# A change to a kernel

A Trainium2 kernel in Tile for eight cores. Each change is traced through the code before it is run; then its result is given, and at the end why.

## The inputs

From the reference program:

~~~python
D_MODEL = 2048
BATCH = 1
SEQ = 256
DEPTH = 2
N_MIXERS = 2
N_CONV_LAYERS = (DEPTH + 1) // 2
N_SB_LAYERS = DEPTH // 2
N_HEADS = 16
HEAD_DIM = D_MODEL // N_HEADS
CONV_WIDTH = 31
FFN_CONV_WIDTH = 3
D_FF = 5632
BLOCK_Q = 128
RMS_EPS = 1e-6
LN_EPS = 1e-5
kernel_name = "hybrid_conformer_stickbreaking_convffn_adaln"
_drawn_inputs = setup_float32
def setup_float32(seed: int = 0) -> dict:
    key = jax.random.key(0)
    ks = jax.random.split(key, 24)
    D, F = D_MODEL, D_FF
    nrm = jax.random.normal
    f32 = jnp.float32
    return {
        'x': nrm(ks[0], (BATCH, SEQ, D), f32),
        'c': nrm(ks[1], (BATCH, D), f32),
        'mix_norm_g': 1.0 + 0.01 * nrm(ks[2], (DEPTH, D), f32),
        'mix_mod_w': nrm(ks[3], (DEPTH, D, 3 * D), f32) * (0.5 * D ** -0.5),
        'mix_mod_b': 0.01 * nrm(ks[4], (DEPTH, 3 * D), f32),
        'cv_pw1_w': nrm(ks[5], (N_CONV_LAYERS, D, 2 * D), f32) * D ** -0.5,
        'cv_pw1_b': 0.01 * nrm(ks[6], (N_CONV_LAYERS, 2 * D), f32),
        'cv_dw_w': nrm(ks[7], (N_CONV_LAYERS, CONV_WIDTH, D), f32) * CONV_WIDTH ** -0.5,
        'cv_dw_b': 0.01 * nrm(ks[8], (N_CONV_LAYERS, D), f32),
        'cv_ln_g': 1.0 + 0.01 * nrm(ks[9], (N_CONV_LAYERS, D), f32),
        'cv_ln_b': 0.01 * nrm(ks[10], (N_CONV_LAYERS, D), f32),
        'cv_pw2_w': nrm(ks[11], (N_CONV_LAYERS, D, D), f32) * D ** -0.5,
        'cv_pw2_b': 0.01 * nrm(ks[12], (N_CONV_LAYERS, D), f32),
        'sb_qkv_w': nrm(ks[13], (N_SB_LAYERS, D, 3 * D), f32) * D ** -0.5,
        'sb_o_w': nrm(ks[14], (N_SB_LAYERS, D, D), f32) * D ** -0.5,
        'ffn_norm_g': 1.0 + 0.01 * nrm(ks[15], (DEPTH, D), f32),
        'ffn_mod_w': nrm(ks[16], (DEPTH, D, 3 * D), f32) * (0.5 * D ** -0.5),
        'ffn_mod_b': 0.01 * nrm(ks[17], (DEPTH, 3 * D), f32),
        'ffn_up_w': nrm(ks[18], (DEPTH, D, 2 * F), f32) * D ** -0.5,
        'ffn_dw_w': nrm(ks[19], (DEPTH, FFN_CONV_WIDTH, 2 * F), f32) * FFN_CONV_WIDTH ** -0.5,
        'ffn_dw_b': 0.01 * nrm(ks[20], (DEPTH, 2 * F), f32),
        'ffn_down_w': nrm(ks[21], (DEPTH, F, D), f32) * F ** -0.5,
        'final_norm_g': 1.0 + 0.01 * nrm(ks[22], (D,), f32),
    }
def setup_float32(seed=0):
    import zlib
    import numpy as np
    out = dict(_drawn_inputs(seed))
    spreads = {}
    factors = {'mix_norm_g': 8.0,
     'mix_mod_b': 5.209,
     'cv_pw1_b': 8.0,
     'cv_dw_b': 8.0,
     'cv_ln_g': 8.0,
     'cv_ln_b': 21.606,
     'cv_pw2_b': 8.0,
     'ffn_norm_g': 8.0,
     'ffn_mod_b': 5.09,
     'ffn_dw_b': 8.0,
     'final_norm_g': 32.481}
    for name, (base, spread) in spreads.items():
        noise = np.random.default_rng([zlib.crc32(name.encode()), seed]).standard_normal(out[name].shape)
        drawn = base * np.exp(spread * noise) if base else spread * noise
        out[name] = __import__('jax').numpy.asarray(drawn.astype(out[name].dtype))
    for name, factor in factors.items():
        out[name] = (out[name] * factor).astype(out[name].dtype)
    return out
def setup_inputs():
    return {k: jnp.asarray(v).astype(jnp.bfloat16) for k, v in setup_float32(0).items()}
~~~

## The kernel

This version passes the check below. Parts that the changes do not touch are left out, as marked.

~~~python
import math
import ml_dtypes
import numpy as np
from concourse import bass, mybir
BF = mybir.dt.bfloat16
F32 = mybir.dt.float32
AF = mybir.ActivationFunctionType
OP = mybir.AluOpType
AX = mybir.AxisListType
ALL = [list(range(8))]
D = 2048
RMS_EPS = 1e-6
# ... lines 13 to 42 left out
        tc.manual_schedule(engines={eng.PE, eng.DVE, eng.Activation, eng.Pool, eng.SP}),
    ):
        Kernel(tc, nc, ins, out, cp, wp, ap, tp, pp).run()
class Kernel:
    def __init__(self, tc, nc, ins, out, cp, wp, ap, tp, pp):
        self.tc, self.nc, self.ins, self.out = tc, nc, ins, out
        self.cp, self.wp, self.ap, self.tp, self.pp = cp, wp, ap, tp, pp
        self.wd, self.wbytes, self.wlast = [], 0, None
    def mm(self):
        return self.pp.tile([128, 512], F32, name="mm", tag="mm", bufs=4)
    def cv(self):
        return self.pp.tile([128, 512], F32, name="cv", tag="cv", bufs=2)
    def ms(self):
        return self.pp.tile([128, 512], F32, name="ms", tag="ms", bufs=2)
    def junk(self, n):
        p = self.cv()
        for _ in range(n):
            self.nc.tensor.matmul(p[:, 0:128], self.eyeb, self.eyeb, start=True, stop=True)
    def wdma(self, dst, src):
        ins = self.nc.sync.dma_start(out=dst, in_=src).ins
        size = 2
        for d in dst.shape:
            size *= d
        self.wbytes += size
        while len(self.wd) > 1 and self.wd[0][1] <= self.wbytes - WINDOW:
            self.wlast = self.wd.pop(0)[0]
        if self.wlast is not None:
            self.tc.add_manual_dep(
                ins,
                self.wlast.name,
                mybir.DependencyInfo(mybir.DependencyClass.Sync, mybir.DependencyReason.DATA),
# ... lines 74 to 86 stand in the diff
        self.setup()
        evs = []
        evs = [self.ap.tile([128, 8, ZW // 2], F32, name=f"evz{h}") for h in range(2)]
        self.evz = [evs, evs]
        self.evv = [self.ap.tile([128, 8, 256], BF, name=f"evv{h}") for h in range(2)]
# ... lines 92 to 103 left out
    def gather(self, dst, src, a2a=False, cols=None):
        dst = dst if cols is None else dst[:, :, 0:cols]
        s = self.cc.sems[self.nsem]
        self.nsem += 1
        if a2a:
            inc = self.cc.remote_dma_broadcast_einops(dst[:], src, remote_sem=s, rearrange="R p S f -> S p R f")
        else:
            inc = self.cc.remote_dma_broadcast_einops(dst[:], src, remote_sem=s, repeat="R p f -> S p R f")
        self.cc.wait_inc(s, inc, acquire=[dst[:]])
    def setup(self):
        nc, ins, cp = self.nc, self.ins, self.cp
# ... lines 115 to 117 left out
        self.pid = nc.sync.partition_id()
# ... lines 119 to 123 left out
        cstb = cp.tile([128, 3, 128], BF, name="cst_sb")
        a = nc.scalar
        a.dma_start(out=cstb[:], in_=cst[:].rearrange("p (a b) -> p a b", a=3))
        self.x_in = cp.tile([128, 2, 256], BF, name="x_in")
        a.dma_start(out=self.x_in[:], in_=ins["x"][0].rearrange("(h p) c -> p h c", p=128))
        G1 = cp.tile([10, 256], BF, name="G1")
        G2 = cp.tile([31, 256], BF, name="G2")
        G3 = cp.tile([13, 256], BF, name="G3")
        S3 = self.ap.tile([8, 2, 704], BF, name="S3", tag="rsend", bufs=2)
        g = nc.gpsimd
        mb = lambda n, p: ins[n].rearrange("l (j c) -> l j c", c=2048)[:, :, bass.ds(p * 256, 256)]
        a.dma_start(out=G2[:, :], in_=ins["cv_dw_w"][0])
        a.dma_start(out=G1[8:10, :], in_=ins["mix_norm_g"][:, :])
        g.dma_start(out=G1[0:6, :], in_=mb("mix_mod_b", gpid))
        g.dma_start(out=G1[6:8, :], in_=ins["cv_pw1_b"][0].rearrange("(j c) -> j c", c=2048)[:, bass.ds(gpid * 256, 256)])
        gv = lambda n: ins[n].rearrange("r (g c) -> r g c", g=2)[:, :, bass.ds(gpid * 704, 704)]
        g.dma_start(
            out=S3[0:6, :, :],
            in_=ins["ffn_dw_w"].rearrange("l k (g c) -> (l k) g c", g=2)[:, :, bass.ds(gpid * 704, 704)],
        )
# ... lines 144 to 159 stand in the diff
        nc.tensor.transpose(p[:, 0:16], S1[:], self.eyeb[0:16, 0:16])
        nc.scalar.activation(self.sc[:], p[:, 0:16], AF.Silu)
        f = cp.tile([128, 2, 128], F32, name="cst_f")
        nc.vector.tensor_copy(f[:], cstb[:, 0:2, :])
        self.eye, self.tri = f[:, 0, :], f[:, 1, :]
        self.oneb = cp.tile([128, 1], BF, name="oneb")
        nc.vector.memset(self.oneb[:], 1.0)
        self.ones = cp.tile([128, 128], F32, name="ones")
        nc.vector.memset(self.ones[:], 1.0)
        self.dn = [self.wp.tile([128, 6, 1024], BF, name=f"dn{q}") for q in range(2)]
        self.act = self.ap.tile([128, 6, 256], BF, name="act")
        for t in (*self.dn, self.act):
            nc.gpsimd.memset(t[64:128, 5, :], 0.0)
        self.xs = cp.tile([128, 2, 256], F32, name="xs")
        for h in range(2):
            p = self.pp.tile([128, 256], BF, name="trp", tag="ms", bufs=2)
            for t in range(2):
                nc.tensor.transpose(p[:, t * 128 : t * 128 + 128], self.x_in[:, h, t * 128 : t * 128 + 128], self.eyeb)
            nc.vector.tensor_copy(self.xs[:, :, h * 128 : h * 128 + 128], p[:].rearrange("p (t f) -> p t f", t=2))
        self.V1 = cp.tile([128, 2, 10], F32, name="V1")
        self.V2 = cp.tile([128, 2, 31], F32, name="V2")
# ... lines 181 to 187 stand in the diff
        self.wsum = cp.tile([128, 2, 11], F32, name="wsum")
    def rows(self, G, n, V, scale):
        p = self.pp.tile([128, 2, 64], BF, name="trp", tag="ms", bufs=2)
        for t in range(2):
            self.nc.tensor.transpose(p[:, t, 0:n], G[:, t * 128 : t * 128 + 128], self.eyeb[0:n, 0:n])
        self.nc.vector.tensor_scalar(out=V[:], in0=p[:, :, 0:n], scalar1=scale, scalar2=None, op0=OP.mult)
    def diag(self, out, col, e):
        if e == 0:
            self.nc.vector.tensor_scalar(out=out, in0=self.eyeb, scalar1=col, scalar2=None, op0=OP.mult)
        elif e == 1:
            self.nc.scalar.activation(out, self.eyeb, AF.Copy, scale=col)
        else:
            self.nc.gpsimd.tensor_scalar(out=out, in0=self.eyeb, scalar1=col, scalar2=None, op0=OP.mult)
    def make_dg31(self, lo, hi, engines):
        for n, i in enumerate(range(lo, hi)):
            self.diag(self.dg31[:, i, :], self.V2[:, i // 31, i % 31 : i % 31 + 1], engines[n % len(engines)])
    def load_v3(self):
        nc = self.nc
        S3 = self.S3
        comb = self.cp.tile([8, 2, 64], BF, name="comb")
        nc.vector.tensor_copy(comb[:], S3[:, :, 256:320])
        p = self.pp.tile([128, 11, 8], BF, name="trp", tag="ms", bufs=2)
        for m in range(11):
            pair, gv = divmod(m, 2)
            c = pair * 128 if pair < 2 else 320 + (pair - 2) * 128
            src = comb[:].rearrange("r g c -> r (g c)") if m == 10 else S3[:, gv, c : c + 128]
            nc.tensor.transpose(p[:, m, :], src, self.eyeb[0:8, 0:8])
        nc.vector.tensor_copy(self.V3[:], p[:])
        for l in range(2):
# ... lines 217 to 235 stand in the diff
        for j in parts:
            w = self.mod_w.pop((s, j))
            for t in range(2):
                c = j * 2 + t
                for k in range(16):
# ... lines 241 to 243 left out
        V, b0 = (self.V1, 3 * (s // 2)) if s % 2 == 0 else (self.V, 3 * (s // 2))
        lo, hi = min(parts), max(parts) + 1
        m = self.cp.tile([128, 6], F32, name=f"mod{s}_{lo}")
        nc.vector.tensor_tensor(
            out=m[:, lo * 2 : hi * 2].rearrange("p (j t) -> p j t", t=2),
            in0=p[:, lo * 2 : hi * 2].rearrange("p (j t) -> p j t", t=2),
            in1=V[:, :, b0 + lo : b0 + hi].rearrange("p t j -> p j t"),
            op=OP.add,
        )
        return m
    def mod_A(self, s, m):
        g = self.V1[:, :, 8 + s // 2] if s % 2 == 0 else self.V[:, :, 6 + s // 2]
        A = self.cp.tile([128, 2], F32, name=f"A{s}")
        self.nc.vector.scalar_tensor_tensor(
# ... lines 258 to 278 stand in the diff
        self.nc.vector.tensor_scalar(
            out=payf[:, 130:131], in0=p[:, 0:1], scalar1=1.0 / D, scalar2=RMS_EPS / 8, op0=OP.mult, op1=OP.add
        )
    def rsqrt(self, x, side=None):
        v = self.nc.vector
        y = self.tp.tile([128, 3], F32, name="rsy")
        t = self.tp.tile([128, 3], F32, name="rst")
        xh = self.tp.tile([128, 1], F32, name="rsx")
# ... lines 287 to 290 left out
        v.tensor_scalar(out=xh[:], in0=x[:], scalar1=0.5, scalar2=None, op0=OP.mult)
        v.tensor_scalar(
            out=y[:, 0:1].bitcast(I32), in0=t[:, 0:1].bitcast(I32), scalar1=-1, scalar2=0x5F3759DF, op0=OP.mult, op1=OP.add
        )
        for i in range(2):
            yi, ti = y[:, i : i + 1], t[:, i + 1 : i + 2]
            v.scalar_tensor_tensor(out=ti, in0=yi, scalar=xh[:], in1=yi, op0=OP.mult, op1=OP.mult)
            if i == 0 and side:
                side()
            v.scalar_tensor_tensor(out=y[:, i + 1 : i + 2], in0=ti, scalar=1.5, in1=yi, op0=OP.subtract, op1=OP.mult)
        return y[:, 2:3]
    def rstd_a(self, s, h):
        ss = self.tp.tile([128, 1], F32, name="ss")
        self.nc.vector.tensor_reduce(out=ss[:], in_=self.evz[s % 2][h][:, :, 130], axis=AX.X, op=OP.add)
        return self.rsqrt(ss)
    def rstd_b(self, y):
        nc = self.nc
        p = self.ms()
        nc.tensor.matmul(p[:, 0:128], y.to_broadcast([128, 128]), self.eye, start=True, stop=True)
        r = self.ap.tile([128, 128], F32, name="rbc", tag="rbc", bufs=3)
        nc.scalar.copy(r[:], p[:, 0:128])
        return r
    def proj(self, s, h, lhs):
        p = self.mm()
        n = 129 if h == 0 else 128
        ev = self.evz[s % 2][h][:].bitcast(BF)
        for k in range(16):
            r, t = divmod(k, 2)
# ... lines 319 to 333 stand in the diff
        self.ffn(1)
    def load_pw1(self):
        w = self.ins["cv_pw1_w"][0]
        self.pw1 = [self.load_cols(w, self.pid * 256 + 2048 * j) for j in range(2)]
    def conformer(self):
        nc = self.nc
        self.load_up(0)
        self.load_down(0)
        self.load_mod(1, (2,))
        self.load_mod(2, (1, 0, 2))
        w = self.ins["sb_qkv_w"][0]
        self.qkv = [self.load_cols(w, self.pid * 256 + 2048 * j) for j in range(3)]
        self.ow = self.load_cols(self.ins["sb_o_w"][0])
        self.load_mod(3, (1, 0))
        gp = self.ap.tile([128, 2, 286], BF, name="gp")
# ... lines 349 to 401 stand in the diff
        if h == 0:
            nc.vector.tensor_tensor(out=bv, in0=pv[:, 128:129], in1=self.V1[:, t, 6:7], op=OP.add)
            nc.vector.tensor_scalar(
                out=bg, in0=pg[:, 128:129], scalar1=self.V1[:, t, 7:8], scalar2=0.5, op0=OP.add, op1=OP.mult
            )
        vt = self.tp.tile([128, 128], F32, name="vt")
        gt = self.tp.tile([128, 128], F32, name="gt")
        nc.vector.tensor_tensor(out=gt[:], in0=pg[:, 0:128], in1=r[:], op=OP.mult)
        nc.scalar.activation(gt[:], gt[:], AF.Tanh, bias=bg, scale=0.5)
        nc.vector.tensor_tensor(out=vt[:], in0=pv[:, 0:128], in1=r[:], op=OP.mult)
        nc.scalar.activation(vt[:], vt[:], AF.Identity, bias=bv)
        nc.vector.scalar_tensor_tensor(
            out=gp[:, t, 30 + h * 128 : 158 + h * 128], in0=gt[:], scalar=1.0, in1=vt[:], op0=OP.add, op1=OP.mult
        )
    def conv_tile(self, h, t, gp):
        nc = self.nc
        p = self.cv()
        for k in range(31):
            nc.tensor.matmul(
                p[:, 0:128],
                self.dg31[:, t * 31 + k, :],
                gp[:, t, h * 128 + k : h * 128 + k + 128],
# ... lines 424 to 435 stand in the diff
        for i in range(2):
            for t in range(2):
                nc.tensor.matmul(p[:, i : i + 1], self.vb[:, i, t, :], self.oneb[:], start=t == 0, stop=t == 1)
        st = self.tp.tile([128, 3], F32, name="lnst")
# ... lines 440 to 446 stand in the diff
        nc.vector.tensor_reduce(out=st[:, 0:3], in_=self.evs[h][:].rearrange("p r c -> p c r"), axis=AX.X, op=OP.add)
        p = self.ms()
        bc = lambda i: p[:, i * 128 : i * 128 + 128].unsqueeze(1).to_broadcast([128, 2, 128])
        nc.tensor.matmul(p[:, 0:128], st[:, 0:1].to_broadcast([128, 128]), self.eye, start=True, stop=True)
        nc.vector.scalar_tensor_tensor(
            out=st[:, 3:4], in0=st[:, 0:1], scalar=st[:, 2:3], in1=st[:, 1:2], op0=OP.mult, op1=OP.add
# ... lines 453 to 458 stand in the diff
            nc.vector.tensor_tensor(out=v[:, t, :], in0=v[:, t, :], in1=p[:, 128:256], op=OP.mult)
            nc.scalar.activation(
                pay[:, t, :], v[:, t, :], AF.Silu, scale=self.V[:, t, 10:11], bias=self.V[:, t, 11:12]
            )
        self.gather(self.evv[h], pay[:].rearrange("p t f -> p (t f)"))
    def colproj(self, w, h, mg):
        nc = self.nc
        for t in range(2):
            p = self.mm()
            for k in range(16):
                r, tt = divmod(k, 2)
                nc.tensor.matmul(
                    p[:, 0:128],
                    w[:, k, t * 128 : t * 128 + 128],
                    self.evv[h][:, r, tt * 128 : tt * 128 + 128],
                    start=k == 0,
                    stop=k == 15,
                )
            x = self.xs[:, t, h * 128 : h * 128 + 128]
            nc.vector.scalar_tensor_tensor(
                out=x, in0=p[:, 0:128], scalar=mg[:, 4 + t : 5 + t], in1=x, op0=OP.mult, op1=OP.add
            )
    def load_up(self, l):
        w = self.ins["ffn_up_w"][l]
        self.up = [self.wp.tile([128, 16, n], BF, name=f"up{q}", tag=f"up{q}") for q, n in enumerate((768, 640))]
        for q, parts in enumerate((((0, 320), (5888, 448)), ((320, 384), (5632, 256)))):
            o = 0
            for c0, n in parts:
                self.load_k(self.up[q][:, :, o : o + n], w[:, bass.ds(self.pid * 704 + c0, n)], 4 if n < 320 else 2)
                o += n
    def load_down(self, l):
# ... lines 490 to 511 stand in the diff
        def evac(m, h, p):
            if h == 0:
                nc.scalar.activation(u[:, m, 0:2], p[:, 128:129].to_broadcast([128, 2]), AF.Copy, scale=-1.0)
                nc.scalar.activation(
                    C[:, m : m + 1],
                    p[:, 128:129],
                    AF.Identity,
                    scale=self.wsum[:, l, m : m + 1],
# ... lines 520 to 556 stand in the diff
                def job(m=m):
                    q, c = where[m]
                    p = self.proj(s, h, lambda k: up[q][:, k, c : c + 128])
# ... lines 560 to 582 stand in the diff
                if not send:
                    send.append(self.ap.tile([128, 8, 256], BF, name="rsend", tag="rsend", bufs=2))
                p = self.mm()
                for i, k in enumerate((0, 1, 5, 2, 3, 4)):
                    nc.tensor.matmul(
                        p[:, 0:128],
                        dn[M // 8][:, k, (M % 8) * 128 : (M % 8) * 128 + 128],
# ... lines 590 to 596 left out
                else:
                    nc.scalar.copy(o, p[:, 0:128])
# ... lines 599 to 601 left out
        st = {}
        def gate():
            st["g"] = self.mod(s, (2,))
        def resid(h):
            p = self.ms()
            for r in range(8):
                nc.tensor.matmul(p[:, 0:256], self.eyeb, self.evr[h][:, r, :], start=r == 0, stop=r == 7)
            for t in range(2):
                x = self.xs[:, t, h * 128 : h * 128 + 128]
                nc.vector.scalar_tensor_tensor(
                    out=x,
                    in0=p[:, t * 128 : t * 128 + 128],
                    scalar=st["g"][:, 4 + t : 5 + t],
                    in1=x,
# ... lines 616 to 626 stand in the diff
                self.A2 = self.mod_A(2, self.m2)
            def gate2():
                self.mg2 = self.mod(2, (2,))
# ... lines 630 to 666 stand in the diff
        def tile(h, m):
            w = self.qkv[m // 2]
            return self.proj(2, h, lambda k: w[:, k, (m % 2) * 128 : (m % 2) * 128 + 128])
        def evac(h, m, p):
            if h == 0:
                nc.scalar.copy(bias[:, m : m + 1], p[:, 128:129])
            tmp = self.tp.tile([128, 128], F32, name="qt")
            nc.vector.tensor_tensor(out=tmp[:], in0=p[:, 0:128], in1=st["r", h][:], op=OP.mult)
            nc.scalar.activation(T[:, m, h * 128 : h * 128 + 128], tmp[:], AF.Identity, bias=bias[:, m : m + 1])
        def vtr(h):
            p = self.pp.tile([128, 256], BF, name="trp", tag="ms", bufs=2)
            for hd in range(2):
                nc.tensor.transpose(p[:, hd * 128 : hd * 128 + 128], T[:, 4 + hd, h * 128 : h * 128 + 128], self.eyeb)
# ... lines 680 to 716 left out
        def stick(h):
            nb = h + 1
            z, sp = st["ze", h]
            sps = self.mm()
            a = self.tp.tile([128, 512], BF, name="a", bufs=2)
            for b in reversed(range(nb)):
                d = slice(b * 256, b * 256 + 256)
                nc.tensor.matmul(sps[:, d], self.tri, sp[:, d], start=True, stop=b == nb - 1)
                if b < nb - 1:
                    nc.tensor.matmul(sps[:, d], self.ones[:], sp[:, 256:512], start=False, stop=True)
                nc.vector.tensor_tensor(out=z[:, d], in0=z[:, d], in1=sps[:, d], op=OP.subtract)
                nc.scalar.activation(a[:, d], z[:, d], AF.Exp)
            st["a", h] = a
        def mix(h):
            nb = h + 1
            a = st["a", h]
            op = self.cv()
            for hd in range(2):
                for b in range(nb):
                    c = (b * 2 + hd) * 128
                    nc.tensor.matmul(
                        op[:, hd * 128 : hd * 128 + 128], vtok[:, b, hd, :], a[:, c : c + 128], start=b == 0, stop=b == nb - 1
                    )
            pay = self.ap.tile([128, 256], BF, name="payv", tag="payv", bufs=2)
            nc.vector.tensor_copy(pay[:], op[:, 0:256])
            self.gather(self.evv[h], pay[:])
        y = self.rstd_a(2, 0)
        ps = [tile(0, 0), tile(0, 1)]
        st["r", 0] = self.rstd_b(y)
        for m in range(2):
# ... lines 747 to 780 stand in the diff
        sq = self.tp.tile([128, 2, 128], BF, name="sq")
        xg = self.tp.tile([128, 2, 128], BF, name="xg")
        p = self.ms()
        pt = self.pp.tile([128, 256], BF, name="trp2", tag="cv", bufs=2)
        pay = self.ap.tile([128, 256], BF, name="payv", tag="payv", bufs=2)
        for t in range(2):
            nc.scalar.activation(sq[:, t, :], xs[:, t, :], AF.Square)
            nc.tensor.matmul(p[:, 0:1], sq[:, t, :], self.oneb[:], start=t == 0, stop=t == 1)
            nc.vector.tensor_scalar(
                out=xg[:, t, :], in0=xs[:, t, :], scalar1=self.V[:, t, 8:9], scalar2=None, op0=OP.mult
            )
        st = self.tp.tile([128, 1], F32, name="fss")
        nc.vector.tensor_scalar(
            out=st[:], in0=p[:, 0:1], scalar1=1.0 / D, scalar2=RMS_EPS / 8, op0=OP.mult, op1=OP.add
        )
        self.gather(self.evf[h], st[:])
        for t in range(2):
            nc.tensor.transpose(pt[:, t * 128 : t * 128 + 128], xg[:, t, :], self.eyeb)
        nc.scalar.copy(pay[:], pt[:])
        self.gather(self.evz[0][h], pay[:].bitcast(F32), cols=128)
    def final(self, h):
        nc = self.nc
        ss = self.tp.tile([128, 1], F32, name="ss")
        nc.vector.tensor_reduce(out=ss[:], in_=self.evf[h][:, :, 0], axis=AX.X, op=OP.add)
        ss = self.rsqrt(ss)
        ev = self.evz[0][h][:, :, 0:128].bitcast(BF)
        o = self.ap.tile([128, 8, 256], BF, name=f"o{h}", tag="rsend", bufs=2)
        for i in range(4):
            d = slice(i * 2, i * 2 + 2)
            if i % 2:
                nc.scalar.activation(o[:, d, :], ev[:, d, :], AF.Copy, scale=ss)
            else:
                nc.vector.tensor_scalar(out=o[:, d, :], in0=ev[:, d, :], scalar1=ss, scalar2=None, op0=OP.mult)
        for i in range(2):
            nc.sync.dma_start(
                out=self.out[0, h * 128 : h * 128 + 128, i * 1024 : i * 1024 + 1024],
                in_=o[:, i * 4 : i * 4 + 4, :].rearrange("p r c -> p (r c)"),
            )
~~~

## The check

Each version is built for the chip and then run in the instruction-level simulator with its race detector on. The run must end, and the outputs must be finite and agree with the reference within bounds. A version can fail by a data race, a semaphore race, a deadlock, NaN or inf, wrong values, a read of memory that it has not written, or a refusal by the build. The simulator fills memory that was never written with NaN and refuses most reads of bytes that still belong to an earlier tile. Tile gives a tile its slot at its first write; tiles of one tag take their slots in the order in which the code first writes them, while other ready work may be reordered; a deadlock over slots is found when the kernel is built.

## Change 1, to the kernel above

~~~diff
--- before.py
+++ after.py
@@ -74,13 +74,15 @@
                 reason="pace",
             )
         self.wd.append((ins, self.wbytes))
-    def load_k(self, t, w, step=4):
+    def load_k(self, t, w, step=4, between=None):
         w = w.rearrange("(k p) c -> p k c", p=128)
         for k in range(0, 16, step):
             self.wdma(t[:, k : k + step, :], w[:, k : k + step, :])
-    def load_cols(self, w, col=None):
-        t = self.wp.tile([128, 16, 256], BF, name="w8", tag="w8", bufs=6)
-        self.load_k(t, w if col is None else w[:, bass.ds(col, 256)])
+            if between:
+                between()
+    def load_cols(self, w, col=None, between=None):
+        t = self.wp.tile([128, 16, 256], BF, name="w8", tag="w8", bufs=7)
+        self.load_k(t, w if col is None else w[:, bass.ds(col, 256)], between=between)
         return t
     def run(self):
         nc, ins = self.nc, self.ins
@@ -144,16 +146,20 @@
         g.dma_start(out=S3[6:8, :, :], in_=gv("ffn_dw_b"))
         self.mod_w = {}
         self.load_mod(0, (1, 0))
-        self.load_pw1()
+        w = ins["cv_pw1_w"][0]
+        self.pw1 = [self.load_cols(w, self.pid * 256)]
         q = nc.sync
-        q.dma_start(out=G3[0:6, :], in_=mb("ffn_mod_b", self.pid))
-        q.dma_start(out=G3[6:8, :], in_=ins["ffn_norm_g"][:, :])
-        q.dma_start(out=G3[8:9, :], in_=ins["final_norm_g"][:].rearrange("(a c) -> a c", a=1))
-        for i, n in enumerate(("cv_dw_b", "cv_ln_g", "cv_ln_b", "cv_pw2_b")):
-            q.dma_start(out=G3[9 + i : 10 + i, :], in_=ins[n][:, :])
-        self.load_mod(0, (2,))
+        small = [(G3[0:6, :], mb("ffn_mod_b", self.pid)), (G3[6:8, :], ins["ffn_norm_g"][:, :])]
+        small += [(G3[8:9, :], ins["final_norm_g"][:].rearrange("(a c) -> a c", a=1))]
+        small += [(G3[9 + i : 10 + i, :], ins[n][:, :]) for i, n in enumerate(("cv_dw_b", "cv_ln_g", "cv_ln_b", "cv_pw2_b"))]
+        def one():
+            if small:
+                dst, src = small.pop(0)
+                q.dma_start(out=dst, in_=src)
+        self.pw1.append(self.load_cols(w, self.pid * 256 + 2048, between=one))
+        self.load_mod(0, (2,), between=one)
+        self.load_mod(1, (1, 0))
         self.pw2 = self.load_cols(ins["cv_pw2_w"][0])
-        self.load_mod(1, (1, 0))
         self.eyeb, self.neg = cstb[:, 0, :], cstb[:, 2, :]
         self.sc = cp.tile([128, 16], BF, name="sc")
         p = self.pp.tile([128, 128], BF, name="trp", tag="ms", bufs=2)
@@ -181,7 +187,7 @@
         self.V = cp.tile([128, 2, 13], F32, name="V")
         self.V3 = cp.tile([128, 11, 8], F32, name="V3")
         self.rows(G2, 31, self.V2, 0.5)
-        self.dg31 = cp.tile([128, 62, 128], BF, name="dg31", tag="dgA")
+        self.dg31 = cp.tile([128, 62, 128], BF, name="dg31", tag="big")
         self.make_dg31(0, 33, (0, 0, 1))
         self.rows(G1, 10, self.V1, 1.0)
         self.S3, self.G3 = S3, G3
@@ -217,19 +223,10 @@
             nc.vector.tensor_reduce(
                 out=self.wsum[:, l, :], in_=self.V3[:, :, l * 3 : l * 3 + 3], axis=AX.X, op=OP.add
             )
-    def new_dg3(self, l):
-        return self.cp.tile([128, 33, 128], BF, name=f"dg3_{l}", tag="dgA" if l else "dgB")
-    def dg3_jobs(self, l, dg, ms, engines):
-        return [
-            lambda n=n, m=m, k=k: self.diag(
-                dg[:, m * 3 + k, :], self.V3[:, m, l * 3 + k : l * 3 + k + 1], engines[n % len(engines)]
-            )
-            for n, (m, k) in enumerate((m, k) for m in ms for k in range(3))
-        ]
-    def load_mod(self, s, parts):
+    def load_mod(self, s, parts, between=None):
         w = self.ins["mix_mod_w" if s % 2 == 0 else "ffn_mod_w"][s // 2]
         for j in parts:
-            self.mod_w[s, j] = self.load_cols(w, self.pid * 256 + 2048 * j)
+            self.mod_w[s, j] = self.load_cols(w, self.pid * 256 + 2048 * j, between)
     def mod(self, s, parts):
         nc = self.nc
         p = self.ms()
@@ -258,21 +255,27 @@
             out=A[:], in0=m[:, 2:4], scalar=1.0, in1=g, op0=OP.add, op1=OP.mult
         )
         return A
-    def send_z(self, s, h, m, A):
+    def z_ss(self, h):
+        xs = self.xs[:, :, h * 128 : h * 128 + 128]
+        sq = self.tp.tile([128, 2, 128], BF, name="sq")
+        p = self.ms()
+        for t in range(2):
+            self.nc.scalar.activation(sq[:, t, :], xs[:, t, :], AF.Square)
+            self.nc.tensor.matmul(p[:, 0:1], sq[:, t, :], self.oneb[:], start=t == 0, stop=t == 1)
+        return p
+    def send_z(self, s, h, m, A, p=None):
         nc = self.nc
         payf = self.ap.tile([128, ZW // 2], F32, name="pay", tag="pay", bufs=2)
         pay = payf[:].bitcast(BF)
         xs = self.xs[:, :, h * 128 : h * 128 + 128]
         pv = pay[:, 0:260].rearrange("p (t f) -> p t f", t=2)
-        sq = self.tp.tile([128, 2, 128], BF, name="sq")
-        nc.scalar.copy(pv[:, :, 128:130], m[:, 0:2].unsqueeze(2).to_broadcast([128, 2, 2]))
-        p = self.ms()
-        for t in range(2):
-            nc.scalar.activation(sq[:, t, :], xs[:, t, :], AF.Square)
-            nc.tensor.matmul(p[:, 0:1], sq[:, t, :], self.oneb[:], start=t == 0, stop=t == 1)
+        if p is None:
+            p = self.z_ss(h)
+        for t in range(2):
             nc.vector.tensor_scalar(
                 out=pv[:, t, 0:128], in0=xs[:, t, :], scalar1=A[:, t : t + 1], scalar2=None, op0=OP.mult
             )
+        nc.scalar.copy(pv[:, :, 128:130], m[:, 0:2].unsqueeze(2).to_broadcast([128, 2, 2]))
         self.put_ss(payf, p)
         self.gather(self.evz[s % 2][h], payf[:])
     def put_ss(self, payf, p):
@@ -319,15 +322,13 @@
             self.nc.tensor.matmul(p[:, 0:n], lhs(k), ev[:, r, t * 130 : t * 130 + n], start=k == 0, stop=k == 15)
         return p
     def body(self):
+        pss = [self.z_ss(h) for h in range(2)]
         m0 = self.mod(0, (1, 0))
         A0 = self.mod_A(0, m0)
         for h in range(2):
-            self.send_z(0, h, m0, A0)
-        self.junk(24)
+            self.send_z(0, h, m0, A0, pss[h])
+        self.junk(30)
         self.make_dg31(33, 62, (0, 0, 1))
-        self.load_v3()
-        self.rows(self.G3, 13, self.V, 1.0)
-        self.dg = [self.new_dg3(0), None]
         self.conformer()
         self.ffn(0)
         self.attention()
@@ -349,53 +350,52 @@
         nc.vector.memset(gp[:, :, 0:30], 0.0)
         self.bias1 = self.cp.tile([128, 4], F32, name="bias_pw1")
         self.hb1 = self.cp.tile([128, 2], F32, name="hb_pw1")
-        self.cvb = self.ap.tile([128, 2, 2, 128], F32, name="cvb", tag="u")
-        dg0 = self.dg3_jobs(0, self.dg[0], (0, 2, 10, 5, 7, 9, 4, 6, 8, 1, 3), (0, 0, 1))
-        def some(n):
-            for _ in range(n):
-                dg0.pop(0)()
+        self.cvb = self.ap.tile([128, 2, 2, 128], F32, name="cvb", tag="cvq")
         tile = lambda h, j, t: self.proj(0, h, lambda k: self.pw1[j][:, k, t * 128 : t * 128 + 128])
         ps = {}
         y0 = self.rstd_a(0, 0)
-        for j, t in ((0, 0), (0, 1)):
-            ps[0, j, t] = tile(0, j, t)
+        ps[0, 0, 0] = tile(0, 0, 0)
+        ps[0, 0, 1] = tile(0, 0, 1)
         r0 = self.rstd_b(y0)
         y1 = self.rstd_a(0, 1)
         for t in range(2):
             ps[0, 1, t] = tile(0, 1, t)
             self.glu(0, t, ps[0, 0, t], ps[0, 1, t], r0, gp)
-        for t in range(2):
-            ps[1, 0, t] = tile(1, 0, t)
+        self.load_v3()
+        self.rows(self.G3, 13, self.V, 1.0)
+        ps[1, 0, 0] = tile(1, 0, 0)
         r1 = self.rstd_b(y1)
-        st = {}
         for t in range(2):
             self.conv_tile(0, t, gp)
+        ps[1, 0, 1] = tile(1, 0, 1)
+        self.conv_stats(0)
+        for t in range(2):
             ps[1, 1, t] = tile(1, 1, t)
             self.glu(1, t, ps[1, 0, t], ps[1, 1, t], r1, gp)
-        self.conv_stats(0)
         mg = self.mod(0, (2,))
-        some(6)
-        self.conv_tile(1, 0, gp)
-        self.ln_send(0)
-        self.conv_tile(1, 1, gp)
-        self.conv_stats(1)
-        some(6)
+        ln0 = self.ln_a(0)
         m1 = self.mod(1, (1, 0))
         A1 = self.mod_A(1, m1)
         gb = self.tp.tile([128, 2], F32, name="gb")
         nc.vector.tensor_tensor(out=gb[:], in0=mg[:, 4:6], in1=self.V[:, :, 12], op=OP.mult)
+        self.ln_b(0, *ln0)
+        self.conv_tile(1, 0, gp)
         for t in range(2):
             nc.vector.tensor_scalar(
                 out=self.xs[:, t, :], in0=self.xs[:, t, :], scalar1=gb[:, t : t + 1], scalar2=None, op0=OP.add
             )
         self.colproj(self.pw2, 0, mg)
         self.send_z(1, 0, m1, A1)
-        self.ln_send(1)
-        some(len(dg0))
+        self.conv_tile(1, 1, gp)
+        self.conv_stats(1)
+        def ln():
+            self.ln1 = self.ln_a(1)
+        def ln2():
+            self.ln_b(1, *self.ln1)
         def second():
             self.colproj(self.pw2, 1, mg)
             self.send_z(1, 1, m1, A1)
-        self.second = second
+        self.second = [(4, ln), (6, ln2), (9, second)]
     def glu(self, h, t, pv, pg, r, gp):
         nc = self.nc
         bv, bg = self.bias1[:, t : t + 1], self.hb1[:, t : t + 1]
@@ -424,12 +424,12 @@
                 start=k == 0,
                 stop=k == 30,
             )
-        b = self.V[:, t, 9:10]
         if t == 0:
             self.vb = self.tp.tile([128, 2, 2, 128], BF, name="cvsb", bufs=2)
-        nc.scalar.activation(self.vb[:, 1, t, :], p[:, 0:128], AF.Square, bias=b)
-        nc.vector.tensor_scalar(out=self.cvb[:, h, t, :], in0=p[:, 0:128], scalar1=b, scalar2=None, op0=OP.add)
-        nc.scalar.activation(self.vb[:, 0, t, :], p[:, 0:128], AF.Identity, bias=b)
+        v = self.cvb[:, h, t, :]
+        nc.vector.tensor_scalar(out=v, in0=p[:, 0:128], scalar1=self.V[:, t, 9:10], scalar2=None, op0=OP.add)
+        nc.scalar.activation(self.vb[:, 1, t, :], v, AF.Square)
+        nc.vector.tensor_copy(self.vb[:, 0, t, :], v)
     def conv_stats(self, h):
         nc = self.nc
         p = self.ms()
@@ -440,7 +440,7 @@
         nc.vector.tensor_scalar(out=st[:, 0:2], in0=p[:, 0:2], scalar1=1.0 / D, scalar2=None, op0=OP.mult)
         nc.vector.tensor_scalar(out=st[:, 2:3], in0=p[:, 0:1], scalar1=-1.0 / D, scalar2=None, op0=OP.mult)
         self.gather(self.evs[h], st[:])
-    def ln_send(self, h):
+    def ln_a(self, h):
         nc = self.nc
         v = self.cvb[:, h]
         st = self.tp.tile([128, 5], F32, name="lnr")
@@ -453,6 +453,10 @@
         )
         nc.vector.tensor_scalar(out=st[:, 4:5], in0=st[:, 3:4], scalar1=0.0, scalar2=LN_EPS, op0=OP.max, op1=OP.add)
         rs = self.rsqrt(st[:, 4:5], lambda: nc.vector.tensor_tensor(out=v, in0=v, in1=bc(0), op=OP.subtract))
+        return p, rs
+    def ln_b(self, h, p, rs):
+        nc = self.nc
+        v = self.cvb[:, h]
         nc.tensor.matmul(p[:, 128:256], rs.to_broadcast([128, 128]), self.eye, start=True, stop=True)
         pay = self.ap.tile([128, 2, 128], BF, name="payv", tag="payv", bufs=2)
         for t in range(2):
@@ -490,22 +494,21 @@
         w = self.ins["ffn_down_w"][l]
         for q in range(2):
             t = self.dn[q]
-            cs = slice(q * 1024, q * 1024 + 1024)
-            for i, r0 in enumerate((0, 128, 320, 448, 576)):
-                self.wdma(t[:, i, :], w[r0 : r0 + 128, cs])
-            self.wdma(t[0:64, 5, :], w[256:320, cs])
+            for c in range(0, 1024, 256):
+                cs = slice(q * 1024 + c, q * 1024 + c + 256)
+                ts = slice(c, c + 256)
+                self.wdma(t[:, 0:2, ts], w[0:256, cs].rearrange("(k p) c -> p k c", p=128))
+                self.wdma(t[:, 2:5, ts], w[320:704, cs].rearrange("(k p) c -> p k c", p=128))
+                self.wdma(t[0:64, 5, ts], w[256:320, cs])
     def ffn(self, l):
         nc = self.nc
         s = 2 * l + 1
-        dg, up, dn, act = self.dg[l], self.up, self.dn, self.act
+        up, dn, act = self.up, self.dn, self.act
         if l == 0:
             self.load_up(1)
             self.load_mod(3, (2,))
-            self.dg[1] = self.new_dg3(1)
-            dg1 = self.dg3_jobs(1, self.dg[1], range(11), (0, 0, 1))
-        u = self.ap.tile([128, 11, 258], BF, name="u", tag="u")
+        u = self.cp.tile([128, 11, 258], F32, name="u", tag="big")
         C = self.ap.tile([128, 11], F32, name="C", tag="C")
-        held = {}
         rb = {}
         where = {0: (0, 0), 2: (0, 128), 10: (0, 256), 5: (0, 384), 7: (0, 512), 9: (0, 640)}
         where |= {4: (1, 0), 6: (1, 128), 8: (1, 256), 1: (1, 384), 3: (1, 512)}
@@ -520,37 +523,33 @@
                     bias=self.V3[:, m, 6 + l : 7 + l],
                 )
             nc.vector.tensor_tensor(out=u[:, m, 2 + h * 128 : 130 + h * 128], in0=p[:, 0:128], in1=rb[h][:], op=OP.mult)
-        def conv(m, h):
-            p = self.cv()
-            for k in range(3):
-                nc.tensor.matmul(
-                    p[:, 0:128], dg[:, m * 3 + k, :], u[:, m, h * 128 + k : h * 128 + k + 128], start=k == 0, stop=k == 2
-                )
+        ys = {}
+        def conv_a(m, h):
+            y = self.tp.tile([128, 128], F32, name="cy", bufs=10)
+            ys[m, h] = y
+            tap = lambda k: (u[:, m, h * 128 + k : h * 128 + k + 128], self.V3[:, m, l * 3 + k : l * 3 + k + 1])
+            nc.scalar.activation(y[:], tap(0)[0], AF.Identity, scale=tap(0)[1], bias=C[:, m : m + 1])
+            return y, tap
+        def conv_b(m, h, y, tap):
+            for k in (1, 2):
+                nc.vector.scalar_tensor_tensor(out=y[:], in0=tap(k)[0], scalar=tap(k)[1], in1=y[:], op0=OP.mult, op1=OP.add)
+            if m == 10:
+                sg = self.tp.tile([128, 128], F32, name="sgc", bufs=2)
+                nc.scalar.activation(sg[64:128, :], y[0:64, :], AF.Silu)
+                ys["s", h] = sg
+            elif m % 2 == 0:
+                nc.scalar.activation(y[:], y[:], AF.Silu)
+        def conv_c(m, h):
             hs = slice(h * 128, h * 128 + 128)
-            c = C[:, m : m + 1]
             if m == 10:
-                sg = self.tp.tile([64, 128], F32, name="sgc")
-                nc.scalar.activation(sg[:], p[0:64, 0:128], AF.Silu, bias=c[0:64])
-                nc.vector.scalar_tensor_tensor(
-                    out=act[0:64, 5, hs], in0=p[64:128, 0:128], scalar=c[64:128], in1=sg[:], op0=OP.add, op1=OP.mult
-                )
-            elif m in (0, 2):
-                sg = self.tp.tile([128, 128], F32, name="hold", bufs=10)
-                nc.scalar.activation(sg[:], p[:, 0:128], AF.Silu, bias=c)
-                held[m, h] = sg
-            elif m in (5, 7, 9):
-                v = self.tp.tile([128, 128], F32, name="hold", bufs=10)
-                nc.scalar.activation(v[:], p[:, 0:128], AF.Identity, bias=c)
-                held[m, h] = v
-            elif m in (1, 3):
-                nc.vector.scalar_tensor_tensor(
-                    out=act[:, m // 2, hs], in0=p[:, 0:128], scalar=c, in1=held[m - 1, h][:], op0=OP.add, op1=OP.mult
-                )
-            else:
-                sg = self.tp.tile([128, 128], F32, name="sg")
-                nc.scalar.activation(sg[:], p[:, 0:128], AF.Silu, bias=c)
-                nc.vector.tensor_tensor(out=act[:, m // 2, hs], in0=sg[:], in1=held[m + 1, h][:], op=OP.mult)
-        wait, pend = [], []
+                y, sg = ys.pop((m, h)), ys.pop(("s", h))
+                nc.vector.tensor_tensor(out=act[0:64, 5, hs], in0=y[64:128, :], in1=sg[64:128, :], op=OP.mult)
+            elif (m ^ 1, h) in done:
+                a, b = ys.pop((m, h)), ys.pop((m ^ 1, h))
+                nc.vector.tensor_tensor(out=act[:, m // 2, hs], in0=a[:], in1=b[:], op=OP.mult)
+            done.add((m, h))
+        done = set()
+        wait, pa, pb, pc = [], [], [], []
         def ups(h, ms):
             out = []
             for m in ms:
@@ -560,23 +559,29 @@
                     wait.append((m, h, p))
                     if h in rb:
                         ev()
-                    if len(pend) > 2:
-                        conv(*pend.pop(0))
                 out.append(job)
             return out
         def ev():
             while wait:
                 m, h, p = wait.pop(0)
                 evac(m, h, p)
-                pend.append((m, h))
+                step()
+                pa.append((m, h, *conv_a(m, h)))
+        def step():
+            while pc:
+                conv_c(*pc.pop(0))
+            while pa:
+                j = pa.pop(0)
+                conv_b(*j)
+                pc.append(j[:2])
+        def flush():
+            step()
+            step()
         def ra(h):
             st["y", h] = self.rstd_a(s, h)
         def rbj(h):
             rb[h] = self.rstd_b(st["y", h])
             ev()
-        def flush():
-            while pend:
-                conv(*pend.pop(0))
         def down(h):
             send = []
             def job(M):
@@ -616,11 +621,14 @@
                     op0=OP.mult,
                     op1=OP.add,
                 )
-        A, B = (0, 2, 10, 5, 7, 9), (4, 6, 8, 1, 3)
+        A, B = (5, 7, 9, 0, 2, 10), (1, 3, 4, 6, 8)
         a0 = ups(0, A)
-        jobs = [lambda: ra(0)] + a0[:2] + [lambda: rbj(0)] + a0[2:3] + [self.second] + a0[3:]
-        b0 = ups(0, B)
-        jobs += b0[:2] + [lambda: ra(1)] + b0[2:] + [lambda: rbj(1), gate] + ups(1, A)
+        jobs = [a0[0], a0[1], lambda: rbj(0)] + a0[2:] + ups(0, B)
+        jobs.insert(0, lambda: ra(0))
+        for i, f in reversed(self.second):
+            jobs.insert(i, f)
+        jobs.insert(-2, lambda: ra(1))
+        jobs += [lambda: rbj(1)] + ups(1, A) + ups(1, B) + [flush, gate]
         if l == 0:
             def mods2():
                 self.m2 = self.mod(2, (1, 0))
@@ -630,37 +638,35 @@
             def mods3():
                 self.m3 = self.mod(3, (1, 0))
                 self.A3 = self.mod_A(3, self.m3)
-            def send1():
+            def res1():
                 resid(1)
+            def z1():
                 self.send_z(2, 1, self.m2, self.A2)
-            jobs += [mods2] + down(0)
-            tail = ups(1, B) + [flush, gate2] + down(1)
-            tail.insert(4, lambda: resid(0))
-            tail.insert(6, lambda: self.send_z(2, 0, self.m2, self.A2))
-            n = len(jobs)
-            jobs += tail
-            for i, j in enumerate(jobs):
-                j()
-                if i > 4 and dg1:
-                    dg1.pop(0)()
-            self.load_down(1)
-            self.second = send1
-            self.mods3 = mods3
-        else:
-            jobs += down(0)
-            tail = ups(1, B) + [flush] + down(1)
-            tail.insert(4, lambda: resid(0))
-            tail.insert(5, lambda: self.send_final(0))
-            tail.insert(11, lambda: self.final(0))
-            jobs += tail
+            d1 = down(1)
+            jobs += down(0) + [mods2] + d1[:6] + [lambda: resid(0)] + d1[6:10]
+            jobs += [lambda: self.send_z(2, 0, self.m2, self.A2)] + d1[10:]
             for j in jobs:
                 j()
+            self.load_down(1)
+            self.second = [res1, z1]
+            self.mods3, self.gate2 = mods3, gate2
+        else:
+            d = [down(0), down(1)]
+            for c in range(8):
+                for h in range(2):
+                    jobs += d[h][2 * c : 2 * c + 2]
+            for j in jobs:
+                j()
+            self.junk(24)
+            resid(0)
+            self.send_final(0)
             resid(1)
             self.send_final(1)
+            self.final(0)
             self.final(1)
     def attention(self):
         nc = self.nc
-        T = self.ap.tile([128, 6, 256], BF, name="qkvT", tag="u")
+        T = self.ap.tile([128, 6, 256], BF, name="qkvT", tag="cvq")
         vtok = self.ap.tile([128, 2, 2, 128], BF, name="vtok")
         bias = self.cp.tile([128, 6], F32, name="bias_qkv")
         st = {}
@@ -747,34 +753,35 @@
             evac(0, m, ps[m])
         for m in range(2, 6):
             evac(0, m, tile(0, m))
-            if m == 4:
-                self.second()
+            if m in (3, 4):
+                self.second[m - 3]()
         nc.scalar.preload_act_table_set("natural_log_exp_and_others")
         vtr(0)
         score(0)
-        self.mods3()
+        self.gate2()
         y = self.rstd_a(2, 1)
-        ps = [tile(1, 0), tile(1, 1)]
+        ps = [tile(1, 0)]
         st["r", 1] = self.rstd_b(y)
-        for m in range(2):
-            evac(1, m, ps[m])
         stick(0)
+        evac(1, 0, ps[0])
+        evac(1, 1, tile(1, 1))
+        mix(0)
         evac(1, 2, tile(1, 2))
         evac(1, 3, tile(1, 3))
-        mix(0)
+        self.mods3()
+        self.colproj(self.ow, 0, self.mg2)
+        self.send_z(3, 0, self.m3, self.A3)
         evac(1, 4, tile(1, 4))
         evac(1, 5, tile(1, 5))
         score(1)
         vtr(1)
-        self.colproj(self.ow, 0, self.mg2)
-        stick(1)
-        self.send_z(3, 0, self.m3, self.A3)
-        mix(1)
-        nc.scalar.preload_act_table_set("silu_and_others")
+        def end():
+            mix(1)
+            nc.scalar.preload_act_table_set("silu_and_others")
         def second():
             self.colproj(self.ow, 1, self.mg2)
             self.send_z(3, 1, self.m3, self.A3)
-        self.second = second
+        self.second = [(4, lambda: stick(1)), (6, end), (9, second)]
     def send_final(self, h):
         nc = self.nc
         xs = self.xs[:, :, h * 128 : h * 128 + 128]
~~~

### Trace

1. The hunks in order:
- `load_k`/`load_cols`: a `between` hook; tag `w8` goes from 6 to 7 slots.
- `setup`: the G3 DMAs interleave with the second `cv_pw1_w` load and the `mod_w` load; `load_mod(1, (1, 0))` precedes `pw2`. `dg31` takes tag `big`.
- `new_dg3` and `dg3_jobs` go.
- `z_ss` is split out of `send_z`; it takes an `ms` PSUM tile and returns it.
- `body`: both `z_ss` tiles before `mod(0, ...)`; `junk(30)`; `load_v3`/`rows` move into `conformer`.
- `conformer`, `conv_tile`, `ln_a`/`ln_b`: reordered; `cvb` takes tag `cvq`.
- `load_down`: column pieces. `ffn`: the 3-tap convolution leaves TensorE for ScalarE and VectorE; `u` is F32 in tag `big`; `cy` has 10 slots.
- `attention`: `gate2`, `mods3`, `stick(1)`, `mix(1)` move; `T` takes `cvq`.

2. Space. One `w8` slot is 16·256·2 = 8192 bytes per partition, added. Removed: `dgB`, 33·128·2 = 8448. `big` is max(62·128·2 = 15872, 11·258·4 = 11352) = 15872, the old `dgA` size. Tag `u` was 11·258·2 = 5676; `cvq` is 6·256·2 = 3072. Ten `cy` equal ten `hold`. The total falls.

3. `w8` order: m0.1, m0.0, pw1a, pw1b, m0.2, m1.1, m1.0 fill seven slots. pw2 is the eighth and needs the slot of m0.1, read by `mod(0, (1, 0))`. Do the G3 rows sit behind that wait? `small` holds 2+1+4 = 7 entries; the pw1b hook runs 4 times and the m0.2 hook 4 times, so all 7 are issued before pw2. Late in the list, m3.2 needs the slot of m2.2, freed by `gate2` in `attention`; `load_down(1)` is queued behind it and feeds only `ffn(1)`. No cycle there.

4. `z_ss`: `sq` is written by ScalarE, then `matmul(p[:, 0:1], ..., start=t == 0, stop=t == 1)`. It reads `self.xs` and `self.oneb`, both written in `setup`. Operands are legal. The lifetime of `p` is another matter: its reader is now `put_ss`, inside `send_z`.

5. Count the `ms` slots in `body`. `ms()` has `bufs=2`.
- `z_ss(0)`: tile P0, first slot.
- `z_ss(1)`: tile P1, second slot.
- `mod(0, (1, 0))` opens with `p = self.ms()`: tile P2, a third live request.
The `setup` tiles of tag `ms` were all read out before `body`, so they leave both slots free but not a third. P2's matmuls need P0 or P1 released. A tile is released after all its accessors.

6. Who reads P0 last? `put_ss(payf, p)`, a VectorE `tensor_scalar` with `in0=p[:, 0:1]`, reached only in `send_z(0, 0, m0, A0, pss[0])`. P1's is the same call for h=1. In code order VectorE has first `m`'s `tensor_tensor` in `mod`, which reads P2; then `mod_A`; then the two `pv` writes with `scalar1=A[:, t : t + 1]`; then `put_ss`. So with code order: the P2 matmul waits for P0's release, P0's release for `put_ss`, `put_ss` is behind the `tensor_tensor`, and that waits for the P2 matmul. A cycle.

7. Can reordering open it? `put_ss` takes no value from `m0`: it reads P0 and writes `payf[:, 130:131]`, which is bf16 columns 260–261, outside `pv`'s 0:260. One thing stands against moving it up. The kernel runs under `tc.manual_schedule(engines={eng.PE, eng.DVE, eng.Activation, eng.Pool, eng.SP})`, which names VectorE among the engines ordered by hand. This route leads back to P2. In the old `send_z`, the `ms` tile was taken after `mod` had been evacuated, so at most two were live.

8. PSUM elsewhere in tag `ms`. `ln_a(0)` holds one tile while `mod(1, (1, 0))` takes the other; `ln_b(0)` follows. In `ffn(0)` the inserts give ra, a0[0], a0[1], rbj(0), ln, a0[2], a0[3], ln2, with no second tile held between. Those fit two slots; only `body` asks for three.

9. `mm` in `conformer`: tiles 000, 001, 010, then `glu` frees 000 and 010; 011; later 100, 101, 110, 111. At most four are live, and there are four slots.

10. `ffn` tail. `cy` run for h=0: 5, 7, 9, 0, 2, 10, 1, 3, 4, 6, 8. At `conv_a(3)`, `conv_c` has run through 10, so 5, 7, 9, 0, 2, 1, 3 are live: seven of ten. `conv_c(1)` then frees 0 and 1. For m=10, `sg[64:128, :]` is filled from `y[0:64, :]`; the product reads `y[64:128, :]` and `sg[64:128, :]`, the same start quadrant, as the Trainium skill advises for two SBUF inputs of one VectorE instruction. `done` is bound before any job runs. `u[:, m, 0:2]` is written at h=0 before the taps read it.

11. `load_down`: rows 0–255, 320–703 and 256–319 land in k 0–1, 2–4 and 5, the old mapping. `mg2` is set by `gate2` before the first `colproj(self.ow, 0, self.mg2)`; `m3` is set by `mods3` before `send_z(3, 0, ...)`. `stick(1)` runs at job 4 of `ffn(1)`, after `score(1)`, and `end` and `second` follow it.

12. Weighing: the rest of the change holds in the printed lines. The fault is in `body`: three `ms` tiles for two slots, with the releasing reads placed behind the consumer of the third. It is met at the start of `body`, on every schedule that keeps VectorE in code order, and would show as a slot deadlock at the build. The only doubt is whether the builder could lift `put_ss` ahead; step 7 speaks against it. The forecast is a deadlock.

Verdict before the run: it deadlocks (chance of passing: 14 in 100).

### Result

The version deadlocked.

~~~text
concourse.bass_interp.DeadlockException: Deadlock detected!
Tile ms_279 (needed by I-280, InstMatmult from kernel.py::238) is waiting for a slot of tag 'ms' (without tag= or offset=, a tile's tag is its name) of pool 'ps' (bufs=2); all of that tag's slots are held by ms_268, ms_274.
Tile w8_174 (needed by I-175, InstDMACopy from kernel.py::62) is waiting for a slot of tag 'w8' (without tag= or offset=, a tile's tag is its name) of pool 'wts' (bufs=7); all of that tag's slots are held by w8_132, w8_137, w8_142, w8_147, w8_156, w8_164, w8_169.
If the tiles on a line above must be live at the same time, raise bufs= for their tag or give some of them another tag.
Core 0, ins I-176, InstDMACopy from kernel.py::62 deadlocked waiting for instruction I-175, InstDMACopy from kernel.py::62 to start in instruction I-176
Core 0, ins I-177, InstDMACopy from kernel.py::62 deadlocked waiting for instruction I-176, InstDMACopy from kernel.py::62 to start in instruction I-177
Core 0, ins I-281, InstMatmult from kernel.py::238 deadlocked waiting for instruction I-280, InstMatmult from kernel.py::238 to start in instruction I-281
Core 0, ins I-282, InstMatmult from kernel.py::238 deadlocked waiting for instruction I-281, InstMatmult from kernel.py::238 to start in instruction I-282
Core 0, ins I-287, InstMatmult from kernel.py::238 deadlocked waiting for instruction I-286, InstMatmult from kernels/tile_own_a9e56af
~~~

## Trying a fix

Steps 5 and 6 found it: ms_268 and ms_274 are the two z_ss tiles, ms_279 is the tile of mod(0, (1, 0)), likely written at line 238. w8_174 is pw2 (step 3), only waiting behind that mod. Tag mm is idle in body and can carry both sums.

~~~diff
--- before.py
+++ after.py
@@ -256,8 +256,9 @@
         )
         return A
-    def z_ss(self, h):
+    def z_ss(self, h, p=None):
         xs = self.xs[:, :, h * 128 : h * 128 + 128]
         sq = self.tp.tile([128, 2, 128], BF, name="sq")
-        p = self.ms()
+        if p is None:
+            p = self.ms()
         for t in range(2):
             self.nc.scalar.activation(sq[:, t, :], xs[:, t, :], AF.Square)
@@ -323,5 +324,5 @@
         return p
     def body(self):
-        pss = [self.z_ss(h) for h in range(2)]
+        pss = [self.z_ss(h, self.mm()) for h in range(2)]
         m0 = self.mod(0, (1, 0))
         A0 = self.mod_A(0, m0)
~~~

The mod tile now finds both ms slots free, so VectorE can reach both put_ss calls. The two sums hold two of four mm slots; tiles 000 and 001 take the others, and 010 follows both releases. PSUM stays at eight banks, and the early sums are kept. Later ms tiles never exceed two. The remaining risk is a second fault hidden by this early stop, in the rewritten convolution, the w8 queue or the reordered attention. Chance of passing: 77 in 100.

The patched version passed the check.

The run confirms that nothing else in change 1 stopped the check once `ms` was free for `mod`; the patched version was not run on a chip. The patch cures the fault for the check. It keeps the early `z_ss`, adding waits of the `mm` tiles 010 and 011 for a slot, likely already released in code order. That line 238 is in `mod`, and that later `ms` use never exceeds two, rest partly on left-out lines. No other printed place needs mending.

## Why change 1 failed

The rule comes from the message and the code's `bufs=2`: a tile waits while its tag's slots are all held, so the reader that frees a slot must not depend on a tile that needs that slot to be freed first. The passing kernel took the `ms` tile inside `send_z`, after `mod` had been evacuated.

On a chip. The build stops while the instructions are being ordered, so no program exists and nothing reaches a chip.

The trace in hindsight. The forecast was right. The deciding steps 5 and 6 hold: they found the fault. Recounted: seven `w8` loads precede `pw2`; seven G3 entries meet eight hook calls; 62·128·2 is 15872 and 11·258·4 is 11352; seven `cy` tiles are live at `conv_a(3)`.

Step 7 read `manual_schedule` from its printed engine list, an inference. The result settles its doubt: no reordering freed a slot. Step 3 counted `pw2` as the eighth load and named `mod(0, (1, 0))` as the reader of m0.1, but did not say that this `mod` is stuck. The patched version, which leaves the rest of the change alone, supports steps 8 to 11 in the simulator only.

To carry over. When a change splits a tile's producer from its reader and hoists the producer, count the tag's live tiles up to the reader, including every tile of that tag requested in between by a called function whose result the reader's path needs.
